# A change to a kernel

A Trainium2 kernel in Tile. Each change is traced through the code before it is run; then its result is given, and at the end why.

## The inputs

From the reference program:

~~~python
D_MODEL = 1024
BATCH = 1
SEQ = 512
DEPTH = 2
POOL_WINDOWS = (2, 4, 8, 16)
POOL_GROUP = 64
POOL_WIDTH = POOL_GROUP * len(POOL_WINDOWS)
ATTN_HEADS = 4
ATTN_HEAD_DIM = 64
ATTN_WIDTH = ATTN_HEADS * ATTN_HEAD_DIM
IDX_HEADS = 8
IDX_DIM = 64
TOPK_MAX = 256
Q_BLOCK = 128
HGRN_HEADS = 4
HGRN_EXPAND = 128
HGRN_HEAD_V = 128
HGRN_KW = HGRN_HEADS * HGRN_EXPAND
HGRN_VW = HGRN_HEADS * HGRN_HEAD_V
HGRN_CHUNK = 64
KEY_MAX = 1.0 - 1e-6
REL_BUCKETS = 32
REL_MAX_DIST = 128
D_FF = 2816
N_SUB = 3
DN_ALPHA = (2 * DEPTH) ** 0.25
DN_BETA = (8 * DEPTH) ** -0.25
LN_EPS = 1e-5
RMS_EPS = 1e-6
MIX_WIDTH = POOL_WIDTH + ATTN_WIDTH + HGRN_VW
MIX_IN_WIDTHS = (POOL_WIDTH, ATTN_WIDTH, ATTN_WIDTH, ATTN_WIDTH, IDX_HEADS * IDX_DIM, IDX_DIM, IDX_HEADS,
                 HGRN_KW, HGRN_KW, HGRN_VW, HGRN_VW, 3 * D_MODEL)
MIX_IN_WIDTH = sum(MIX_IN_WIDTHS)
MIX_SPLITS = tuple(int(s) for s in np.cumsum(MIX_IN_WIDTHS)[:-1])
kernel_name = 'hybrid_pool_dsa_hgrn2_block'
def setup_inputs(seed: int = 0) -> dict:
    key = jax.random.key(seed)
    ks = jax.random.split(key, 16)
    f32 = jnp.float32
    def n(k, shape):
        return jax.random.normal(k, shape, f32)
    x = n(ks[0], (BATCH, SEQ, D_MODEL))
    c = n(ks[1], (BATCH, D_MODEL))
    w_ada = n(ks[2], (DEPTH, D_MODEL, N_SUB * 3 * D_MODEL)) * (0.3 * D_MODEL ** -0.5)
    b_ada = 0.01 * n(ks[3], (DEPTH, N_SUB * 3 * D_MODEL))
    ln_g = 1.0 + 0.02 * n(ks[4], (DEPTH, N_SUB, D_MODEL))
    ln_b = 0.02 * n(ks[5], (DEPTH, N_SUB, D_MODEL))
    ffn_w_in = n(ks[6], (DEPTH, 2, D_MODEL, 2 * D_FF)) * D_MODEL ** -0.5
    ffn_w_out = n(ks[7], (DEPTH, 2, D_FF, D_MODEL)) * (DN_BETA * D_FF ** -0.5)
    mix_w_in = n(ks[8], (DEPTH, D_MODEL, MIX_IN_WIDTH)) * D_MODEL ** -0.5
    pool_w = n(ks[9], (DEPTH, len(POOL_WINDOWS), POOL_GROUP, POOL_GROUP)) * POOL_GROUP ** -0.5
    pool_scale = 1.0 + 0.02 * n(ks[10], (DEPTH, POOL_WIDTH))
    rel_bias = 0.5 * n(ks[11], (REL_BUCKETS, ATTN_HEADS))
    hgrn_lb = 1.0 + 0.1 * n(ks[12], (DEPTH, HGRN_KW))
    hgrn_norm_g = 1.0 + 0.02 * n(ks[13], (DEPTH, HGRN_VW))
    row_scale = jnp.concatenate([jnp.full((POOL_WIDTH,), POOL_WIDTH ** -0.5, f32),
                                 jnp.full((ATTN_WIDTH,), ATTN_WIDTH ** -0.5, f32),
                                 jnp.full((HGRN_VW,), HGRN_VW ** -0.5, f32)])
    w_branch = n(ks[14], (DEPTH, MIX_WIDTH, D_MODEL)) * row_scale[None, :, None]
    w_out = n(ks[15], (DEPTH, D_MODEL, D_MODEL)) * (DN_BETA * D_MODEL ** -0.5)
    return {'x': x, 'c': c, 'w_ada': w_ada, 'b_ada': b_ada, 'ln_g': ln_g, 'ln_b': ln_b,
            'ffn_w_in': ffn_w_in, 'ffn_w_out': ffn_w_out, 'mix_w_in': mix_w_in,
            'pool_w': pool_w, 'pool_scale': pool_scale, 'rel_bias': rel_bias,
            'hgrn_lb': hgrn_lb, 'hgrn_norm_g': hgrn_norm_g, 'w_branch': w_branch, 'w_out': w_out}
def setup_inputs(seed=0):
    import zlib
    import numpy as np
    out = dict(_drawn_inputs(seed))
    spreads = {}
    factors = {'b_ada': 5.652,
     'pool_scale': 8.0,
     'hgrn_lb': 8.0,
     'hgrn_norm_g': 28.593,
     'rel_bias': 3.987}
    for name, (base, spread) in spreads.items():
        noise = np.random.default_rng([zlib.crc32(name.encode()), seed]).standard_normal(out[name].shape)
        drawn = base * np.exp(spread * noise) if base else spread * noise
        out[name] = __import__('jax').numpy.asarray(drawn.astype(out[name].dtype))
    for name, factor in factors.items():
        out[name] = (out[name] * factor).astype(out[name].dtype)
    return out
~~~

## The kernel

This version passes the check below. Parts that the changes do not touch are left out, as marked.

~~~python
import math
from contextlib import ExitStack
import numpy as np
import concourse.bass as bass
import concourse.tile as tile
from concourse import mybir
from concourse._compat import with_exitstack
F32 = mybir.dt.float32
F32R = mybir.dt.float32r
U8 = mybir.dt.uint8
AF = mybir.ActivationFunctionType
ALU = mybir.AluOpType
AX = mybir.AxisListType
P = 128
D = 1024
T = 512
DEPTH = 2
DFF = 2816
KT = D // P
NTOK = T // P
NFF = DFF // P
NH = 4
IH = 8
SLOTS = 71
ALPHA = (2 * DEPTH) ** 0.25
LN_EPS = 1e-5
RMS_EPS = 1e-6
KEY_MAX = 1.0 - 1e-6
IDX_SCALE = (64 ** -0.5) * (8 ** -0.5)
TOPK = 128
HALVES = (slice(0, 64), slice(64, 128))
ADA_EVERY = 17000.0
NEG = -1e30
FAR = -3.0e38
MARK = -3.4e38
BW = 640
C_A, C_Q, C_V, C_QI, C_KI, C_HQ, C_HF, C_HI, C_HG, C_G = 0, 256, 768, 1024, 1536, 1608, 2120, 2632, 3144, 3656
K_ID, K_CM, K_RS, K_RC, K_IW, K_SUM, K_OH = 0, 128, 640, 1152, 1184, 1186, 1314
K_MK = K_OH + BW
K_END = K_MK + P + 3 * 256
def shape_constants():
    k = np.zeros((P, K_END), np.float32)
    p = np.arange(P)
    k[:, K_ID:K_ID + P] = np.eye(P)
    k[:, K_SUM:K_SUM + P] = p[:, None] % 32 == p[None, :] % 32
    k[:, K_CM + 384:K_CM + 512] = np.where(p[None, :] <= p[:, None], 0.0, FAR)
    k[:, K_RS:K_RS + T] = (np.arange(T) % 8 != 0)[None, :]
    for g, w in enumerate((2, 4, 8, 16)):
        r = slice(64 * (g % 2), 64 * (g % 2) + 64)
        k[r, K_RC + 16 * (g // 2):K_RC + 16 * (g // 2) + 16] = 1.0 / np.minimum(np.arange(1, 17), w)
        k[r, K_IW + g // 2] = 1.0 / w
# ... lines 52 to 59 left out
    for n, w in enumerate((8, 16, 32)):
        right = p[(p // w) % 2 == 1]
        lv = (p[:, None] // (2 * w) == right[None, :] // (2 * w)) & ((p[:, None] // w) % 2 == 0)
        m[:, P + 256 * n:P + 256 * (n + 1)] = np.tile(lv, (1, 4))
    return k
class Task:
    def __init__(self, gen, t):
        self.gen, self.t, self.want, self.done = gen, t, None, False
class Pace:
    SLACK = {"V": 2500.0, "S": 2500.0, "G": 4000.0}
    MARGIN = 700.0
    def __init__(self, tc):
        self.tc = tc
        self.clk = {"PE": 0.0, "V": 0.0, "S": 0.0, "G": 0.0}
        self.tasks, self.cur, self.free, self.ticks = [], None, 4, 0
    def cost(self, e, op, n, f32):
        if e == "PE":
            return 147.0 if op == "transpose" else (4.0 * n if f32 else max(n, 256)) / 2.4
        if e == "V":
            return 65.0 + n / (1.92 if op in ("tensor_scalar", "tensor_copy") else 0.96)
        if e == "S":
            return 190.0 + n / 1.4
        return 90.0 + n * (1.0 if op == "tensor_scalar" else 2.2)
    def op(self, e, name, aps, f32, ins):
        n = max(math.prod(a.shape[1:]) for a in aps)
        t0 = self.cur.t if self.cur else self.clk["PE"]
        end = max(self.clk[e], t0) + self.cost(e, name, n, f32)
        self.clk[e] = end
        if self.cur:
            self.cur.t = end + 100.0
            if e == "PE":
                self.tc.keep_in_program_order(ins)
    def spawn(self, gen, delay=0.0):
        task = Task(gen, self.clk["PE"] + delay)
        self.tasks.append(task)
        return task
    def ready(self, task):
        if task.want == "PE":
            return self.clk["PE"] >= task.t + self.MARGIN
        if task.want == "bank":
            return self.free > 0
        if task.want is None:
            return True
        if task.want == "tick":
            return self.ticks > task.seen
        if callable(task.want):
            return task.want()
        return self.clk[task.want] <= self.clk["PE"] + self.SLACK[task.want]
    def step(self, task):
        self.cur = task
        try:
            task.want, task.seen = next(task.gen), self.ticks
        except StopIteration:
            task.done = True
            self.tasks.remove(task)
        self.cur = None
    def tick(self):
        if self.cur is None:
            self.ticks += 1
            for task in list(self.tasks):
                while not task.done and self.ready(task):
                    self.step(task)
    def join(self, *tasks):
        while not all(t.done for t in tasks):
            self.tick()
            if not all(t.done for t in tasks):
                self.clk["PE"] += 200.0
class Paced:
    def __init__(self, pace, eng, name):
        self.pace, self.eng, self.name = pace, eng, name
    def __getattr__(self, op):
        f = getattr(self.eng, op)
        def call(*a, **k):
            ins = f(*a, **k)
            if op != "dma_start":
                out = [k["out"] if "out" in k else a[0]]
                if self.name != "PE":
                    out += [v for v in (*a, *k.values()) if hasattr(v, "shape")]
                self.pace.op(self.name, op, out, self.name == "PE" and a[1].dtype == F32, ins)
            return ins
        return call
@with_exitstack
def kernel_body(
    ctx: ExitStack,
    tc: tile.TileContext,
    x: bass.AP,
    c: bass.AP,
    w_ada: bass.AP,
    b_ada: bass.AP,
    ln_g: bass.AP,
    ln_b: bass.AP,
    ffn_w_in: bass.AP,
    ffn_w_out: bass.AP,
    mix_w_in: bass.AP,
    pool_w: bass.AP,
    pool_scale: bass.AP,
    rel_bias: bass.AP,
    hgrn_lb: bass.AP,
    hgrn_norm_g: bass.AP,
    w_branch: bass.AP,
    w_out: bass.AP,
    consts: bass.AP,
    out: bass.AP,
):
    nc = tc.nc
    pace = Pace(tc)
    V, S, G, PE = (Paced(pace, e, n) for e, n in ((nc.vector, "V"), (nc.scalar, "S"), (nc.gpsimd, "G"), (nc.tensor, "PE")))
    cp = ctx.enter_context(tc.tile_pool(name="cp", bufs=1))
    wp = ctx.enter_context(tc.tile_pool(name="wp", bufs=SLOTS))
    rp = ctx.enter_context(tc.tile_pool(name="rp", bufs=2))
    hp = ctx.enter_context(tc.tile_pool(name="hp", bufs=3))
    sp = ctx.enter_context(tc.tile_pool(name="sp", bufs=8))
    ap = ctx.enter_context(tc.tile_pool(name="ap", bufs=2))
    mp = ctx.enter_context(tc.tile_pool(name="mp", bufs=2))
    pm = ctx.enter_context(tc.tile_pool(name="pm", bufs=4, space=bass.MemoryType.PSUM))
    pq = ctx.enter_context(tc.tile_pool(name="pq", bufs=4, space=bass.MemoryType.PSUM))
    dp = ctx.enter_context(tc.tile_pool(name="dp", bufs=1, space=bass.MemoryType.DRAM))
    def slot(name, dt=F32):
        return wp.tile([P, T], dt, name=name, tag="w")
    def bank(name):
        return pm.tile([P, 512], F32, name=name, tag="mm")
    def sbank(name):
        return pq.tile([P, 512], F32, name=name, tag="sm")
    def claim(name):
        while pace.free == 0:
            yield "bank"
        pace.free -= 1
        return sbank(name)
    def drop():
        pace.free += 1
    def small(w, name):
        return sp.tile([P, w], F32, name=name, tag="s%d" % w)
    kc = cp.tile([P, K_OH], F32, name="kc")
    nc.sync.dma_start(kc[:, 0:P], consts[:, 0:P])
    ident = kc[:, K_ID:K_ID + P]
    cm = kc[:, K_CM:K_CM + T]
    rs_mask = kc[:, K_RS:K_RS + T]
    mk = cp.tile([P, P + 768], U8, name="mk")
    ones = cp.tile([P, 1], F32, name="ones")
    V.memset(ones, 1.0)
    mhalf = cp.tile([P, 4], F32, name="mhalf")
    V.memset(mhalf, -0.5)
    def load_masks():
        nc.sync.dma_start(kc[:, P:K_OH], consts[:, P:K_OH])
        for o in (0, 448):
            mf = slot("mf")
            nc.sync.dma_start(mf[:, 0:448], consts[:, K_MK + o:K_MK + o + 448])
            G.tensor_copy(mk[:, o:o + 448], mf[:, 0:448])
    def rows_T(srcs, n, dst):
        r = slot("rows")
        o = 0
        for ap, m in srcs:
            nc.sync.dma_start(r[o:o + m, 0:P], ap)
            o += m
        ps = sbank("ps_rows")
        PE.transpose(ps[:, 0:n], r[0:n, 0:P], ident[0:n, 0:n])
        V.tensor_copy(dst, ps[:, 0:n])
    parT = cp.tile([P, 28], F32, name="parT")
    rows_T([(c.rearrange("o (r p) -> (o r) p", p=P), 8),
            (pool_scale.rearrange("l (r p) -> (l r) p", p=P), 4),
            (hgrn_norm_g.rearrange("l (r p) -> (l r) p", p=P), 8),
            (hgrn_lb.rearrange("l (r p) -> (l r) p", p=P), 8)], 28, parT)
    condT = cp.tile([P, 8], F32, name="condT")
    S.activation(condT, parT[:, 0:8], AF.Silu)
    psT, ngT, lbT = parT[:, 8:12], parT[:, 12:20], parT[:, 20:28]
    badaT = cp.tile([P, 144], F32, name="badaT")
    for l in range(DEPTH):
        rows_T([(b_ada[l:l + 1].rearrange("l (r p) -> (l r) p", p=P), 72)], 72, badaT[:, 72 * l:72 * l + 72])
    modT = {}
    def load_raw(src, k, w, name):
        r = rp.tile([P, k, w], F32, name=name, tag="raw")
        nc.sync.dma_start(r, src.rearrange("(k p) c -> p k c", p=P))
        return r
    def ada_chunk(l, j, q, red):
        acc = slot("ada_acc")
        c0 = j * 3072 + q * 512
        for kg in range(4):
            r = ap.tile([P, 2, 512], F32, name="ada_raw", tag="ada_raw")
            tc.keep_in_program_order(nc.sync.dma_start(r, w_ada[l, kg * 256:kg * 256 + 256, c0:c0 + 512].rearrange("(k p) c -> p k c", p=P)))
            for k in range(2):
                kk = kg * 2 + k
                yield "V"
                if kk == 0:
                    V.tensor_scalar(acc, r[:, k], condT[:, 0:1], None, op0=ALU.mult)
                else:
                    V.scalar_tensor_tensor(acc, r[:, k], condT[:, kk:kk + 1], acc, op0=ALU.mult, op1=ALU.add)
        tr = slot("ada_tr")
        V.transpose(tr, acc)
        yield "V"
        V.tensor_reduce(red, tr.rearrange("p (b c) -> p b c", c=32), axis=AX.X, op=ALU.add)
    def ada_sum(l, j, q0, n, red):
        if (l, j) not in modT:
            modT[l, j] = mp.tile([P, 24], F32, name="modT", tag="modT", bufs=4)
        pace.cur.t += 14000.0
        yield "PE"
        ps = yield from claim("ps_ada")
        PE.matmul(ps[:, 0:16 * n], kc[:, K_SUM:K_SUM + P], red[:, 0:16 * n], start=True, stop=True)
        o = (l * 3 + j) * 24 + q0 * 4
        sums = ps[:, 0:16 * n].rearrange("p (r g) -> p g r", g=4)
        for g in range(4):
            r = slice(32 * g, 32 * g + 32)
            V.tensor_tensor(modT[l, j][r, q0 * 4:(q0 + n) * 4], sums[r, g], badaT[r, o:o + 4 * n], op=ALU.add)
        drop()
    def gate_bc(l, j):
        g = small(8, "gt")
        V.tensor_scalar(g, modT[l, j][:, 16:24], 0.5, 0.5, op0=ALU.mult, op1=ALU.add)
        yield "PE"
        ps = yield from claim("ps_gt")
        PE.transpose(ps[0:8, 0:P], g, ident)
        row = mp.tile([8, P], F32, name="grow", tag="grow")
        S.activation(row, ps[0:8, 0:P], AF.Copy)
        drop()
        d = dp.tile([1, D], F32, name="gd_%d_%d" % (l, j))
        G.dma_start(d.rearrange("o (r p) -> (o r) p", p=P), row)
        gate_d[l, j] = d
    gate_d, ada_t, ada_at = {}, {}, [0.0]
    def ada(l, j, qs):
        red = mp.tile([P, 64], F32, name="red", tag="red")
        q0 = qs[0]
        for q in qs:
            yield lambda: pace.clk["PE"] >= ada_at[0]
            ada_at[0] = pace.clk["PE"] + ADA_EVERY
            yield from ada_chunk(l, j, q, red[:, (q - q0) * 16:(q - q0) * 16 + 16])
            if q in (3, 5):
                yield from ada_sum(l, j, q0, q + 1 - q0, red)
                q0 = 4
        yield from gate_bc(l, j)
    def bcast(row, name):
        res = []
        for h in range(2):
            b = slot(name)
            nc.sync.dma_start(b, row[:, h * 512:h * 512 + 512].broadcast_to([P, 512]))
            res.append(b)
        return res
    def split(src, shape):
        hi = hp.tile(shape, F32R, name="whi", tag="hi")
        lo = hp.tile(shape, F32R, name="wlo", tag="lo")
        S.activation(hi, src, AF.Copy)
        V.tensor_tensor(lo, src, hi.bitcast(F32), op=ALU.subtract)
        return hi, lo
    def split_slot(src, name):
        hi, lo = slot(name + "h", F32R), slot(name + "l", F32R)
        S.activation(hi, src, AF.Copy)
        V.tensor_tensor(lo, src, hi.bitcast(F32), op=ALU.subtract)
        return hi, lo
    def mm3(ps, st, mv, first, last):
        (sh, sl), (mh, ml) = st, mv
        PE.matmul(ps, sh, mh, start=first, stop=False)
        PE.matmul(ps, sh, ml, start=False, stop=False)
        PE.matmul(ps, sl, mh, start=False, stop=last)
        pace.tick()
    def proj_T(wt, xs, ps, k0=0, nk=KT, tok=slice(0, T)):
        for k in range(k0, k0 + nk):
            mm3(ps, (wt[0][:, k], wt[1][:, k]), (xs[k][0][:, tok], xs[k][1][:, tok]), k == k0, k == k0 + nk - 1)
    def once(f):
        got = []
        def get():
            if not got:
                got.append(f())
            return got[0]
        return get
    def col_units(Wd, c0, n, fns, w=256):
        for o in range(0, n, w):
            r = once(lambda o=o: load_raw(Wd[:, c0 + o:c0 + o + min(w, n - o)], KT, min(w, n - o), "raw"))
            for u in range(0, min(w, n - o), P):
                cw = min(P, n - o - u)
                yield (lambda r=r, u=u, cw=cw: split(r()[:, :, u:u + cw], [P, KT, cw])), fns[(o + u) // P]
    def row_units(pairs, nk, Wd, n, w, consume, tail=4):
        for dh in range(n):
            ps, held = [], []
            for k0 in range(0, nk, 4):
                kn = min(4, nk - k0)
                r = once(lambda k0=k0, kn=kn, dh=dh: load_raw(Wd[k0 * P:(k0 + kn) * P, dh * w:dh * w + w], kn, w, "raw_d"))
                for o in range(0, kn, 2):
                    def mm(wt, kb=k0 + o, dh=dh, ps=ps, held=held):
                        if not ps:
                            ps += [bank("ps_d") for _ in range(NTOK)]
                        held.append((kb, wt))
                        if nk - tail <= kb < nk - 2:
                            return
                        for t in range(NTOK):
                            tt = slice(t * P, t * P + P)
                            for kb_, (hi, lo) in held:
                                for i in range(2):
                                    ah, al = pairs[kb_ + i]
                                    mm3(ps[t][:, 0:w], (ah[:, tt], al[:, tt]), (hi[:, i], lo[:, i]), kb_ + i == 0, kb_ + i == nk - 1)
                            if kb == nk - 2:
                                consume(dh, t, ps[t])
                        held.clear()
                    yield (lambda r=r, o=o: split(r()[:, o:o + 2], [P, 2, w])), mm
    xt = [[None, None] for _ in range(NTOK)]
    def load_x():
        for t in range(NTOK):
            for h in range(2):
                xt[t][h] = slot("x")
                tc.keep_in_program_order(nc.sync.dma_start(xt[t][h], x[0, t * P:t * P + P, h * 512:h * 512 + 512]))
    modT[0, 0] = mp.tile([P, 24], F32, name="modT", tag="modT", bufs=4)
    gb0 = cp.tile([P, 16], F32, name="gb0")
    raw0 = {}
    def load_first(hf):
        for q in (2 + hf, hf):
            for k in range(KT):
                raw0[q, k] = slot("ada0")
                tc.keep_in_program_order(nc.sync.dma_start(raw0[q, k], w_ada[0, k * P:k * P + P, q * 512:q * 512 + 512]))
# ... lines 364 to 386 left out
    lnT = cp.tile([P, 96], F32, name="lnT")
    omlb = cp.tile([P, 8], F32, name="omlb")
# ... lines 389 to 404 left out
    bias_r = dp.tile([NH, BW], F32, name="bias_r")
    bias_d = dp.tile([NH, P * BW], F32, name="bias_d")
    def make_bias():
# ... lines 408 to 410 left out
        rb = mp.tile([32, NH], F32, name="rb", tag="rb", bufs=1)
# ... lines 412 to 423 left out
    def prep_scales(l, j):
        gb = small(16, "gb")
        mod = modT[l, j]
        o = (l * 3 + j - 1) * 8
        V.scalar_tensor_tensor(gb[:, 0:8], mod[:, 8:16], 1.0, lnT[:, o:o + 8], op0=ALU.add, op1=ALU.mult)
        V.scalar_tensor_tensor(gb[:, 8:16], mod[:, 8:16], 1.0, lnT[:, 48 + o:56 + o], op0=ALU.add, op1=ALU.mult)
        V.tensor_tensor(gb[:, 8:16], gb[:, 8:16], mod[:, 0:8], op=ALU.add)
        return gb
    def prep_half(gb, xs, half, ks=range(KT)):
        for k2 in ks[::2]:
# ... lines 434 to 440 left out
            for k in (k2, k2 + 1):
                hm = mp.tile([P, 256], F32, name="hm", tag="hm", bufs=4)
# ... lines 443 to 453 left out
    def begin_next(l, j, half):
        l, j = (l, j + 1) if j < 2 else (l + 1, 0)
        if l == DEPTH:
            return
        if half == 0:
            if (l, j) in ada_t:
                pace.join(ada_t[l, j])
            xs = [(slot("xh", F32R), slot("xl", F32R)) for _ in range(KT)]
            nxt[l, j] = [xs, prep_scales(l, j)]
        xs, gb = nxt[l, j][0:2]
        nxt[l, j].append(pace.spawn(prep_half(gb, xs, half), max(0.0, max(pace.clk["V"], pace.clk["G"]) - pace.clk["PE"])))
    def entry(l, j, xs, units, evict):
        ws, pss = [], []
        def first(wt, i):
            if i == 0:
                xs.extend(nxt[l, j][0])
                pace.join(nxt[l, j][2])
            ws.append(wt)
            pss.append(bank("ps_e"))
            m = wt[0].shape[2]
            proj_T(wt, xs, pss[i][0:m, 0:256], tok=slice(0, 256))
            if i == len(units) - 1:
                pace.join(nxt[l, j][3])
                for n, w in enumerate(ws):
                    m = w[0].shape[2]
                    proj_T(w, xs, pss[n][0:m, 256:512], tok=slice(256, 512))
                    evict(n, pss[n])
                affine(l if j else l - 1, j - 1 if j else 2)
        for i, (sp_, _) in enumerate(units):
            yield sp_, (lambda wt, i=i: first(wt, i))
    def entry0(xs, units, evict):
        ada_first(0)
        ws, pss = [units[0][0]()], [bank("ps_e") for _ in units]
# ... lines 487 to 504 left out
    def affine(l, j):
        gr = bcast(ln_g[l, j:j + 1], "lng")
        br = bcast(ln_b[l, j:j + 1], "lnb")
        for t in range(NTOK):
            for h in range(2):
                G.tensor_tensor(xt[t][h], xt[t][h], gr[h], op=ALU.mult)
                G.tensor_tensor(xt[t][h], xt[t][h], br[h], op=ALU.add)
    def finish(t, mv, rstd, gr, br):
        nb = small(1, "nb")
        V.scalar_tensor_tensor(nb, mv[:, 0:1], -1.0, rstd, op0=ALU.mult, op1=ALU.mult)
        a, b = xt[t]
        S.activation(b, b, AF.Identity, scale=rstd, bias=nb)
        G.tensor_tensor(b, b, gr[1], op=ALU.mult)
        V.scalar_tensor_tensor(a, a, mv[:, 0:1], gr[0], op0=ALU.subtract, op1=ALU.mult)
        V.scalar_tensor_tensor(a, a, rstd, br[0], op0=ALU.mult, op1=ALU.add)
        (V if t == NTOK - 1 else G).tensor_tensor(b, b, br[1], op=ALU.add)
        for h in range(2):
            nc.sync.dma_start(out[0, t * P:t * P + P, h * 512:h * 512 + 512], xt[t][h])
    def residual_norm(l, j):
        stats, gate, fin = {}, [], []
        final = l == DEPTH - 1 and j == 2
        def consume(dh, t, ps):
            if not gate:
                gate.extend(bcast(gate_d.pop((l, j)), "gate"))
            if t not in stats:
                stats[t] = mp.tile([P, 2, 6], F32, name="stats", tag="stats", bufs=4)
# ... lines 531 to 533 left out
            V.tensor_tensor(tmp, ps, gate[dh], op=ALU.mult)
            V.scalar_tensor_tensor(xt[t][dh], xt[t][dh], ALPHA, tmp, op0=ALU.mult, op1=ALU.add)
            V.bn_stats(out=stats[t][:, dh, :], in_=xt[t][dh])
            if dh == 1:
                mv = small(2, "mv")
                V.bn_aggr(out=mv, in_=stats[t])
                rstd = small(1, "rstd")
                G.tensor_scalar(rstd, mv[:, 1:2], LN_EPS, None, op0=ALU.add)
                G.tensor_tensor(rstd, rstd, mhalf[:, 0:1], op=ALU.pow)
                if final:
                    finish(t, mv, rstd, *fin)
                    return
                for h in range(2):
                    V.tensor_scalar(xt[t][h], xt[t][h], mv[:, 0:1], rstd, op0=ALU.subtract, op1=ALU.mult)
                if t % 2:
                    begin_next(l, j, t // 2)
        return consume
    def ffn(l, f, background):
        j = 2 * f
        xs, hT, gate_ps = [], [], {}
        W1, W2 = ffn_w_in[l, f], ffn_w_out[l, f]
        def evict(n, ps):
            if n == 0:
                background()
            if n % 2 == 0:
                gate_ps[n // 2] = ps
                return
            s = slot("s")
            S.activation(s, gate_ps.pop(n // 2), AF.Silu)
            V.tensor_tensor(s, s, ps, op=ALU.mult)
            hT.append(split_slot(s, "h"))
        def run(n):
            def mm(wt):
                ps = bank("ps_f")
                proj_T(wt, xs, ps)
                evict(n, ps)
            return mm
        units = []
        for i in range(0, NFF, 2):
            g = list(col_units(W1, i * P, 256, (run(2 * i), run(2 * i + 2))))
            u = list(col_units(W1, DFF + i * P, 256, (run(2 * i + 1), run(2 * i + 3))))
            units += [g[0], u[0], g[1], u[1]]
        if l + j:
            yield from entry(l, j, xs, units[0:3], evict)
        else:
            entry0(xs, units[0:3], evict)
        yield from units[3:]
        yield from row_units(hT, NFF, W2, 2, 512, residual_norm(l, j), 6 if l == DEPTH - 1 and f else 4)
    def mixer(l):
        xs = []
        W = mix_w_in[l]
        st = {}
        kiT, qiT, qkT, iv, hq, ya, yb, yc = [], [], [], [], {}, [], [], []
        tasks = {}
        def run(fn):
            def mm(wt):
                ps = bank("ps_m")
                m = wt[0].shape[2]
                proj_T(wt, xs, ps[0:m])
                fn(ps)
            return mm
        def take_ki(ps):
            wi, kh, kl = slot("wi"), slot("kih", F32R), slot("kil", F32R)
            S.activation(wi[64:72], ps[64:72], AF.Copy)
            for r in HALVES:
                S.activation(kh[r], ps[0:64], AF.Copy)
            for r in HALVES:
                V.tensor_tensor(kl[r], ps[0:64], kh[0:64].bitcast(F32), op=ALU.subtract)
            kiT.extend((wi, kh, kl))
            st["wiN"] = mp.tile([P, NTOK, IH], F32, name="wiN", tag="wiN")
        def take_qi(ps):
            for o, r in enumerate(HALVES):
                q = slot("qiT", F32R)
                S.activation(q[r], ps[r], AF.Copy)
                V.tensor_tensor(q[HALVES[1 - o]], ps[r], q[r].bitcast(F32), op=ALU.subtract)
                qiT.append(q)
            if len(qiT) == IH:
                tasks["idx"] = pace.spawn(indexer(st, *kiT, qiT), 600.0)
        def take_qk(n, ps):
            q = slot("qkT")
            S.activation(q, ps, AF.Copy, scale=0.125 if n < 2 else 1.0)
            qkT.append(q)
        def take_v(dh, t, ps):
            if t == 0:
                st["v"] = [slot("vN"), slot("vN2")]
            S.activation(st["v"][t // 2][:, (t % 2) * 256:(t % 2) * 256 + 256], ps[:, 0:256], AF.Copy)
        def take_i(dh, t, ps):
            v = slot("iv")
            S.activation(v, ps, AF.Copy)
            iv.append(v)
        def take_h(kind, h, ps):
            o = slot("hproj")
            S.activation(o, ps, AF.Sigmoid if kind == "f" else AF.Silu, scale=-1.0 if kind == "f" else 1.0)
            hq[kind, h] = o
            if kind == "f":
                tasks[h] = pace.spawn(hgrn_head(l, h, hq["q", h], o, hq["g", h], iv, yc), 600.0)
        def take_a(g2, ps):
            a = slot("a")
            S.activation(a, ps, AF.Copy)
            tasks["a", g2] = pace.spawn(pool_branch(l, g2, a, ya), 600.0)
            if g2 == 1:
                tasks["att"] = pace.spawn(attention(l, qkT, st, tasks["idx"], yb))
        gates = {}
        def take_g(d, b, ps):
            g = slot("gate")
            S.activation(g, ps, AF.Tanh, scale=0.5)
            gates[d, b] = g
        merged, ys = [], []
        def branch(d):
            def mm(wt):
                if not ys:
                    pace.join(*tasks.values())
                    ys.extend(ya + yb + [y for _, y in sorted(yc, key=lambda y: y[0])])
                m = None
                for b, (k0, nk) in enumerate(((0, 2), (2, 2), (4, 4))):
                    ps = bank("ps_br")
                    proj_T(wt, ys, ps, k0=k0, nk=nk)
                    g = gates.pop((d, b))
                    V.scalar_tensor_tensor(g, g, 1.0, ps, op0=ALU.add, op1=ALU.mult)
                    if m is not None:
                        G.tensor_tensor(g, g, m, op=ALU.add)
                    m = g
                merged.append(split_slot(m, "mg"))
            return mm
        def gate_units(i):
            for b in range(3):
                yield from col_units(W, C_G + b * D + i * 256, 256,
                                     [run(lambda ps, d=2 * i + o, b=b: take_g(d, b, ps)) for o in range(2)])
        first = list(col_units(W, C_KI, 72, [None])) + list(col_units(W, C_QI, 512, [run(take_qi)] * 4))
        yield from entry(l, 1, xs, first[0:3], lambda n, ps: take_ki(ps) if n == 0 else take_qi(ps))
        yield from first[3:]
        yield from col_units(W, C_Q, 512, [run(lambda ps, n=n: take_qk(n, ps)) for n in range(4)])
        yield from row_units(xs, KT, W[:, C_V:C_V + 256], 1, 256, take_v)
        yield from row_units(xs, KT, W[:, C_HI:C_HI + 512], 1, 512, take_i)
        for h2 in range(2):
            for kind, base in (("q", C_HQ), ("g", C_HG), ("f", C_HF)):
                yield from col_units(W, base + h2 * 256, 256,
                                     [run(lambda ps, kind=kind, h=2 * h2 + o: take_h(kind, h, ps)) for o in range(2)])
        yield from col_units(W, C_A, 256, [run(lambda ps, g2=g2: take_a(g2, ps)) for g2 in range(2)])
        yield from gate_units(0)
        yield from gate_units(1)
        for i in range(4):
            yield from col_units(w_branch[l], i * 256, 256, [branch(2 * i), branch(2 * i + 1)])
            if i + 2 < 4:
                yield from gate_units(i + 2)
        yield from row_units(merged, KT, w_out[l], 2, 512, residual_norm(l, 1))
    def indexer(st, wi, kh, kl, qiT):
        t0 = pace.cur.t
        yield "PE"
        ps = yield from claim("ps_wi")
        for t in range(NTOK):
            PE.transpose(ps[:, t * IH:t * IH + IH], wi[64:72, t * P:t * P + P], ident[64:72, 64:72])
        V.tensor_scalar(st["wiN"].rearrange("p t h -> p (t h)"), ps[:, 0:NTOK * IH], IDX_SCALE, None, op0=ALU.mult)
        drop()
        sel = st["sel"] = [slot("sel") for _ in range(NTOK)]
        V.tensor_scalar(sel[0][:, 0:P], cm[:, T - P:T], 0.0, NEG, op0=ALU.is_lt, op1=ALU.mult)
        for b in range(1, NTOK):
            w = (b + 1) * P
            sc = sel[b]
            for h in range(IH):
                hs = HALVES[h % 2]
                pace.cur.t = t0
                yield "V"
                yield "PE"
                ps = yield from claim("ps_sc")
                PE.matmul(ps[:, 0:w], qiT[h][:, b * P:b * P + P], kh[:, 0:w], start=True, stop=False)
                PE.matmul(ps[:, 0:w], qiT[h][hs, b * P:b * P + P], kl[hs, 0:w], start=False, stop=True)
                r = slot("relu")
                S.activation(r[:, 0:w], ps[:, 0:w], AF.Relu)
                drop()
                V.scalar_tensor_tensor(sc[:, 0:w], r[:, 0:w], st["wiN"][:, b, h:h + 1], cm[:, T - w:T] if h == 0 else sc[:, 0:w],
                                       op0=ALU.mult, op1=ALU.add)
        for r in range(TOPK // 8):
            for b in range(1, NTOK):
                w = (b + 1) * P
                yield "V"
                m8 = small(8, "m8")
                V.max(out=m8, in_=sel[b][:, 0:w])
                V.match_replace(out=sel[b][:, 0:w], in_to_replace=m8, in_values=sel[b][:, 0:w], imm_value=MARK)
        for b in range(1, NTOK):
            w = (b + 1) * P
            V.tensor_scalar(sel[b][:, 0:w], sel[b][:, 0:w], MARK, NEG, op0=ALU.is_gt, op1=ALU.mult)
    def hgrn_head(l, h, qf, sg, sgate, iv, yc):
        om = omlb[:, 4 * l + h:4 * l + h + 1]
        A = slot("lf")
        yield "V"
        V.tensor_scalar(A, sg, om, KEY_MAX, op0=ALU.mult, op1=ALU.min)
        S.activation(A, A, AF.Ln, scale=-1.0, bias=1.0)
        key = sg
        G.tensor_scalar(key, sg, om, None, op0=ALU.mult)
        yield "V"
        V.tensor_tensor_scan(A, rs_mask, A, 0.0, op0=ALU.mult, op1=ALU.add)
        A3 = A.rearrange("p (b e) -> p b e", e=8)
        Eq, Ek, Pd, Sd = slot("Eq"), slot("Ek"), slot("Pd"), slot("Sd")
        bc = [P, T // 8, 8]
        G.tensor_tensor(Eq.rearrange("p (b e) -> p b e", e=8), A3, A3[:, :, 3:4].broadcast_to(bc), op=ALU.subtract)
        S.activation(Ek, Eq, AF.Exp, scale=-1.0)
        S.activation(Eq, Eq, AF.Exp)
        yield "V"
        V.tensor_tensor(Eq, Eq, qf, op=ALU.mult)
        V.tensor_tensor(Ek, Ek, key, op=ALU.mult)
        G.tensor_tensor(Sd.rearrange("p (b e) -> p b e", e=8), A3[:, :, 7:8].broadcast_to(bc), A3, op=ALU.subtract)
        S.activation(Sd, Sd, AF.Exp)
        S.activation(Pd, A, AF.Exp)
# ... lines 738 to 740 left out
        ps = yield from claim("ps_b")
        for c in range(4):
            cs = slice(c * P, c * P + P)
            PE.matmul(ps[:, cs], Ek[:, cs], Eq[:, cs], start=True, stop=True)
        s4 = sT.rearrange("p (c t) -> p c t", c=4)
        V.copy_predicated(s4, mk[:, 0:P].rearrange("p (o t) -> p o t", o=1).broadcast_to([P, 4, P]), ps.rearrange("p (c t) -> p c t", c=4))
        drop()
        def halves(a, m):
            return a.rearrange("p (b two m) -> p b two m", two=2, m=m)
        for n, m in enumerate((8, 16, 32, 64)):
            yield "V"
            kk, qq = slot("kk"), slot("qq")
# ... lines 753 to 766 left out
            if m < 64:
                V.copy_predicated(dst, mk[:, P + 256 * n:P + 256 * n + 256].rearrange("p (b m) -> p b m", m=m), src)
            else:
                V.tensor_copy(dst[0:64], src[0:64])
            drop()
# ... lines 772 to 776 left out
        ps = yield from claim("ps_kt")
        for c in range(3):
            PE.transpose(ps[:, c * P:c * P + P], kS[:, c * P:c * P + P], ident)
        kT = slot("kT")
        S.activation(kT[:, 0:384], ps[:, 0:384], AF.Copy)
        drop()
        yield "PE"
        ps = yield from claim("ps_st")
        hv = slice(h * P, h * P + P)
        for c in range(3):
            PE.matmul(ps[:, c * P:c * P + P], kT[:, c * P:c * P + P], iv[c][:, hv], start=True, stop=True)
        st = slot("st")
        V.tensor_copy(st[:, 0:P], ps[:, 0:P])
        for c in (1, 2):
            V.scalar_tensor_tensor(st[:, c * P:c * P + P], st[:, c * P - P:c * P], Pd[:, c * P + 127:c * P + 128],
                                   ps[:, c * P:c * P + P], op0=ALU.mult, op1=ALU.add)
        drop()
        yield "PE"
        po = yield from claim("ps_o")
        for c in range(4):
            cs = slice(c * P, c * P + P)
            PE.matmul(po[:, cs], sT[:, cs], iv[c][:, hv], start=True, stop=(c == 0))
            if c:
                PE.matmul(po[:, cs], qP[:, cs], st[:, c * P - P:c * P], start=False, stop=True)
        sq = slot("sq")
        S.activation(sq, po, AF.Square)
        ss = small(4, "ss")
        V.tensor_reduce(ss, sq.rearrange("p (c v) -> p c v", c=4), axis=AX.X, op=ALU.add)
        G.tensor_scalar(ss, ss, 1.0 / P, RMS_EPS, op0=ALU.mult, op1=ALU.add)
        G.tensor_tensor(ss, ss, mhalf, op=ALU.pow)
        on = slot("on")
# ... lines 808 to 811 left out
        ps = yield from claim("ps_y")
# ... lines 813 to 816 left out
        drop()
        yc.append((h, split_slot(y, "yc")))
    def pool_branch(l, g2, a, ya):
        s = a
        for sh in (1, 2, 4, 8)[:2 + 2 * g2]:
            yield "G"
            last = sh == (2, 8)[g2]
            r = slice(64, 128) if last else slice(0, 128)
            s2 = slot("asum")
            if last:
                G.tensor_copy(s2[0:64], s[0:64])
            G.tensor_copy(s2[r, 0:sh], s[r, 0:sh])
            G.tensor_tensor(s2[r, sh:T], s[r, sh:T], s[r, 0:T - sh], op=ALU.add)
            s = s2
        d = slot("d")
        yield "V"
        V.tensor_tensor(d[:, 0:16], s[:, 0:16], kc[:, K_RC + 16 * g2:K_RC + 16 * g2 + 16], op=ALU.mult)
        V.tensor_tensor(d[:, 0:16], d[:, 0:16], a[:, 0:16], op=ALU.subtract)
        V.scalar_tensor_tensor(d[:, 16:T], s[:, 16:T], kc[:, K_IW + g2:K_IW + g2 + 1], a[:, 16:T], op0=ALU.mult, op1=ALU.subtract)
        pw = mp.tile([P, P], F32, name="pw", tag="pw")
        G.memset(pw, 0.0)
        for o in range(2):
            nc.sync.dma_start(pw[64 * o:64 * o + 64, 64 * o:64 * o + 64], pool_w[l, 2 * g2 + o])
        pace.cur.t += 3000.0
        yield "PE"
        pp = yield from claim("ps_pool")
        PE.matmul(pp, pw, d, start=True, stop=True)
        y = slot("yap")
        S.activation(y, pp, AF.Copy, scale=psT[:, 2 * l + g2:2 * l + g2 + 1])
        drop()
        ya.append(split_slot(y, "ya"))
    def attention(l, qkT, st, idx, yb):
        yield lambda: idx.done
        t0 = max(pace.clk["V"], pace.clk["PE"]) + 500.0
        sel, vN = st["sel"], st["v"]
        bt = []
        for h in range(NH):
            b = slot("bt")
            nc.sync.dma_start(b, bias_d[h][127:127 + P * (BW - 1)].rearrange("(p f) -> p f", f=BW - 1)[:, 0:512])
            bt.append(b)
        yt = [slot("yb"), slot("yb2")]
        def block(b):
            pace.cur.t = t0
            w = (b + 1) * P
            po = yield from claim("ps_ao")
            sums = small(4, "sums")
            for h in range(NH):
                hs = slice((h % 2) * 64, (h % 2) * 64 + 64)
                yield "G"
                lg = slot("lg")
                G.tensor_tensor(lg[:, 0:w], bt[h][:, T - w:T], sel[b][:, 0:w], op=ALU.add)
                yield "V"
                yield "PE"
                ps = yield from claim("ps_at")
                PE.matmul(ps[:, 0:w], qkT[h // 2][hs, b * P:b * P + P], qkT[2 + h // 2][hs, 0:w], start=True, stop=True)
                mx = small(1, "amx")
                V.tensor_tensor_reduce(lg[:, 0:w], ps[:, 0:w], lg[:, 0:w], 1.0, -3.4e38, ALU.add, ALU.max, accum_out=mx)
                drop()
                V.tensor_scalar(mx, mx, -1.0, None, op0=ALU.mult)
                S.activation(lg[:, 0:w], lg[:, 0:w], AF.Exp, bias=mx, accum_out=sums[:, h:h + 1])
                yield "PE"
                pt = yield from claim("ps_pt")
                for jj in range(b + 1):
                    PE.transpose(pt[:, jj * P:jj * P + P], lg[:, jj * P:jj * P + P], ident)
                pT = slot("pT")
                S.activation(pT[:, 0:w], pt[:, 0:w], AF.Copy)
                drop()
                yield "PE"
                for jj in range(b + 1):
                    PE.matmul(po[:, h * 64:h * 64 + 64], pT[:, jj * P:jj * P + P],
                              vN[jj // 2][:, (jj % 2) * 256 + h * 64:(jj % 2) * 256 + h * 64 + 64], start=(jj == 0), stop=(jj == b))
            V.reciprocal(sums, sums)
            on = slot("aon")
            V.tensor_tensor(on[:, 0:256].rearrange("p (h e) -> p h e", h=4), po[:, 0:256].rearrange("p (h e) -> p h e", h=4),
                            sums.rearrange("p (h o) -> p h o", o=1).broadcast_to([P, 4, 64]), op=ALU.mult)
            drop()
            yield "PE"
            pt = yield from claim("ps_ot")
            for h2 in range(2):
                PE.transpose(pt[:, h2 * P:h2 * P + P], on[:, h2 * P:h2 * P + P], ident)
            for h2 in range(2):
                S.activation(yt[h2][:, b * P:b * P + P], pt[:, h2 * P:h2 * P + P], AF.Copy)
            drop()
        pair = []
        for b in range(NTOK):
            pair.append(pace.spawn(block(b)))
            yield lambda: sum(not p.done for p in pair) < 2
        yield lambda: all(p.done for p in pair)
        yb.extend(split_slot(yt[h2], "yb") for h2 in range(2))
    def background(l, f):
        def go():
            if f == 0:
                def chain():
                    if l == 0:
                        yield from ada(0, 0, (4, 5))
                        yield from make_bias()
                    yield from ada(l, 1, range(6))
                ada_t[l, 1] = pace.spawn(chain())
                def after():
                    yield lambda: ada_t[l, 1].done
                    yield from ada(l, 2, range(6))
                ada_t[l, 2] = pace.spawn(after())
            elif l + 1 < DEPTH:
                ada_t[l + 1, 0] = pace.spawn(ada(l + 1, 0, range(6)))
        return go
    def trunk():
        for l in range(DEPTH):
            yield from ffn(l, 0, background(l, 0))
            yield from mixer(l)
            yield from ffn(l, 1, background(l, 1))
    held = None
    for sp_, mm in trunk():
        wt = sp_() if sp_ else None
        if held:
            held[1](held[0])
        held = (wt, mm)
    held[1](held[0])
_INS = ['x', 'c', 'w_ada', 'b_ada', 'ln_g', 'ln_b', 'ffn_w_in', 'ffn_w_out', 'mix_w_in', 'pool_w', 'pool_scale',
        'rel_bias', 'hgrn_lb', 'hgrn_norm_g', 'w_branch', 'w_out']
_OUTS = [((1, 512, 1024), 'float32')]
def kernel(**inputs):
    import concourse.bacc as _bacc
    from concourse.bass_utils import run_bass_kernel_spmd as _run
    nc = _bacc.Bacc("TRN2", target_bir_lowering=False, num_devices=1)
    arrays, args = {}, []
    for name in _INS:
        arrays[f"in_{name}_dram"] = np.ascontiguousarray(inputs[name])
    arrays["in_consts_dram"] = shape_constants()
    for name, a in arrays.items():
        args.append(nc.dram_tensor(name, a.shape, mybir.dt.from_np(a.dtype), kind="ExternalInput").ap())
    for i, (shape, dtype) in enumerate(_OUTS):
        dt = mybir.dt.from_np(np.dtype(dtype))
        args.append(nc.dram_tensor(f"out_{i}_dram", shape, dt, kind="ExternalOutput").ap())
# ... lines 950 to 955 left out
~~~

## The check

Each version is built for the chip and then run in the instruction-level simulator with its race detector on. The run must end, and the outputs must be finite and agree with the reference within bounds. A version can fail by a data race, a semaphore race, a deadlock, NaN or inf, wrong values, a read of memory that it has not written, or a refusal by the build. The simulator fills memory that was never written with NaN and refuses most reads of bytes that still belong to an earlier tile. Tile gives a tile its slot at its first write; tiles of one tag take their slots in the order in which the code first writes them, while other ready work may be reordered; a deadlock over slots is found when the kernel is built.

## Change 1, to the kernel above

~~~diff
--- before.py
+++ after.py
@@ -583,7 +583,7 @@
         xs = []
         W = mix_w_in[l]
         st = {}
-        kiT, qiT, qkT, iv, hq, ya, yb, yc = [], [], [], [], {}, [], [], []
+        kiT, qiT, qT, kT, iv, hq, ya, yb, yc = [], [], [], [], [], {}, [], [], []
         tasks = {}
         def run(fn):
             def mm(wt):
@@ -610,9 +610,20 @@
             if len(qiT) == IH:
                 tasks["idx"] = pace.spawn(indexer(st, *kiT, qiT), 600.0)
         def take_qk(n, ps):
-            q = slot("qkT")
-            S.activation(q, ps, AF.Copy, scale=0.125 if n < 2 else 1.0)
-            qkT.append(q)
+            if n < 2:
+                for o, r in enumerate(HALVES):
+                    q = slot("qT", F32R)
+                    S.activation(q[r], ps[r], AF.Copy, scale=0.125)
+                    V.scalar_tensor_tensor(q[HALVES[1 - o]], ps[r], 0.125, q[r].bitcast(F32), op0=ALU.mult, op1=ALU.subtract)
+                    qT.append(q)
+                return
+            kl = slot("kl", F32R)
+            for r in HALVES:
+                kh = slot("kh", F32R)
+                for r2 in HALVES:
+                    S.activation(kh[r2], ps[r], AF.Copy)
+                V.tensor_tensor(kl[r], ps[r], kh[r].bitcast(F32), op=ALU.subtract)
+                kT.append((kh, kl))
         def take_v(dh, t, ps):
             if t == 0:
                 st["v"] = [slot("vN"), slot("vN2")]
@@ -632,7 +643,7 @@
             S.activation(a, ps, AF.Copy)
             tasks["a", g2] = pace.spawn(pool_branch(l, g2, a, ya), 600.0)
             if g2 == 1:
-                tasks["att"] = pace.spawn(attention(l, qkT, st, tasks["idx"], yb))
+                tasks["att"] = pace.spawn(attention(l, qT, kT, st, tasks["idx"], yb))
         gates = {}
         def take_g(d, b, ps):
             g = slot("gate")
@@ -845,7 +856,7 @@
         S.activation(y, pp, AF.Copy, scale=psT[:, 2 * l + g2:2 * l + g2 + 1])
         drop()
         ya.append(split_slot(y, "ya"))
-    def attention(l, qkT, st, idx, yb):
+    def attention(l, qT, kT, st, idx, yb):
         yield lambda: idx.done
         t0 = max(pace.clk["V"], pace.clk["PE"]) + 500.0
         sel, vN = st["sel"], st["v"]
@@ -861,14 +872,15 @@
             po = yield from claim("ps_ao")
             sums = small(4, "sums")
             for h in range(NH):
-                hs = slice((h % 2) * 64, (h % 2) * 64 + 64)
+                hs = HALVES[h % 2]
                 yield "G"
                 lg = slot("lg")
                 G.tensor_tensor(lg[:, 0:w], bt[h][:, T - w:T], sel[b][:, 0:w], op=ALU.add)
                 yield "V"
                 yield "PE"
                 ps = yield from claim("ps_at")
-                PE.matmul(ps[:, 0:w], qkT[h // 2][hs, b * P:b * P + P], qkT[2 + h // 2][hs, 0:w], start=True, stop=True)
+                PE.matmul(ps[:, 0:w], qT[h][:, b * P:b * P + P], kT[h][0][:, 0:w], start=True, stop=False)
+                PE.matmul(ps[:, 0:w], qT[h][hs, b * P:b * P + P], kT[h][1][hs, 0:w], start=False, stop=True)
                 mx = small(1, "amx")
                 V.tensor_tensor_reduce(lg[:, 0:w], ps[:, 0:w], lg[:, 0:w], 1.0, -3.4e38, ALU.add, ALU.max, accum_out=mx)
                 drop()
~~~

### Trace

1. The hunks, in order.
- Name list: `qkT` becomes `qT` and `kT`. Nine names face nine values, with `{}` in `hq`'s place.
- `take_qk`: for n of 0 and 1 it fills two `qT` tiles in F32R. For n of 2 and 3 it fills one `kl` and two `kh`. All come from tag "w", 2048 bytes per partition, with `SLOTS = 71`.
- `take_a` and the `attention` signature pass both lists.
- `hs = HALVES[h % 2]` gives the same slices as before.
- The logits matmul becomes two F32R matmuls into the same bank `ps_at`.

2. Do the head indices match? For n=0, o=0 gives qT[0] and o=1 gives qT[1]; n=1 gives qT[2] and qT[3]. For n=2 the two halves give kT[0] and kT[1], and n=3 gives kT[2] and kT[3]. `col_units` calls them in the order 0, 1, 2, 3 through `fns[(o + u) // P]`. Head h sits in half h % 2, so `qT[h]` and `kT[h]` pair correctly.

3. Is every partition written before it is read? `q[r]` receives hi and `q[HALVES[1 - o]]` receives lo, so all 128 partitions are covered. `kh[r2]` is written for both halves. `kl[r]` is written for r = 0:64 and then 64:128, one shared tile for two heads. The reads are `qT[h][:, ...]`, `kT[h][0][:, 0:w]` and `kT[h][1][hs, 0:w]`. All are covered, which closes a NaN read.

4. Is the arithmetic right? For h=1, partitions 64:128 of `qT[1]` hold hi(q/8) and partitions 0:64 hold q/8 - hi. `kh` holds hi(k) in both halves, so the K=128 matmul gives (qhi + qlo)·khi. The second matmul gives qhi·klo on 64:128. Only lo·lo is missing. The vector form computes (ps*0.125) - hi, and 0.125 is a power of two, so it matches the scaled hi. The values hold.

5. Are the operands legal? `scalar_tensor_tensor` reads `ps[r]` from PSUM and `q[r]` from SBUF, so it has one PSUM tensor and one SBUF tensor. The Trainium skill's PSUM page allows at most one tensor input from PSUM. The output goes to SBUF, in the other half. `take_qi` already makes that shift with a subtraction. The second matmul has both operands at the same partitions `hs`. For b=0 the moving width is 128, and `cost` models such widths as 256 columns of time. That is a matter of speed; the Trainium skill gives no minimum width.

6. Does the accumulation pair hold? The first matmul has `start=True` over [:, 0:w], the second `start=False, stop=True` over the same columns. No yield stands between them, and `claim` gives the bank to this task alone. The skill's PSUM page says matmuls complete in program order. `po` is another bank. `tensor_tensor_reduce` depends on both matmuls through the tile, so no race appears.

7. Can first-write order break within `take_qk`? `kl` is named before `kh`, but it is first written after the first `kh`, which depends only on `ps`. The first `kh` does not wait on `kl`, so this closes.

8. What does the slot demand become? The old form kept 4 tiles from C_Q to the end of attention. The new one keeps 4 + 2 + 4 = 10, so 6 more of the 71 are held throughout that span. A tile whose first write comes in code order while 71 others have later uses can never get a slot.

9. Is the limit near elsewhere? At the end of an FFN, `hT` holds 22 × 2 = 44, `xt` 8, the new `xs` 16, one or two gate tiles and a temporary: 70 or 71. That explains the constant but does not touch this span. The mixer needs its own count.

10. Mixer count when `attention` starts, after the two `take_a` units: `xt` 8 and `xs` 16, the latter held to `gate_units(3)`, make 24. `sel` 4, `vN` 2, `bt` 4 and `yt` 2 make 12. Block pairs hold `lg` and `pT`, 2 to 4. Query and key tiles were 4 and are now 10. The subtotal is 42 to 44 before and 48 to 50 after.

11. What else is alive there? `iv` is 4 until the last head. Finished heads 0 and 1 leave `yc` at 4. The pool branches hold `a`, `asum`, `d` or their `ya` pairs, about 4 to 6. Heads 2 and 3 were spawned by the last `take_h` units, two and three units before attention. Each starts with 3 projections, then `A, Eq, Ek, Pd, Sd`, `sT`, and `kk, qq` per level, 8 to 11 at its widest and about 5 later. With two heads in their later part this adds 10, giving roughly 64 to 68 before and 70 to 74 after. With wide heads the old sum would itself pass 71, so the passing code must be at a narrower moment.

12. The later moment: all gates evicted puts 12 in `gates`. If `attention` still runs then, 24 + 12 + 12 + 4 + `yc` 8 + `ya` 4 gives 64 before the query and key tiles, so 68 before and 74 after. Is attention that late? Its blocks run two at a time, and each head needs one G, one V and three PE yields, several microseconds each. It is spawned before 12 gate units of about 5.1 µs each. It may finish near the middle of the gates, with about 6 held, which gives 68. This moment may be safe; step 11's is the tighter one.

13. Earlier, during top-k with heads 0 and 1: 24 + 10 + `vN` 2 + `iv` 4 + `sel` 4 = 44. Two heads at 11 give 66, and the next projections `q` and `g` for h2=1 add up to 4, so 70. If the indexer's score loop is still open, 8 `qiT`, `kh` and `kl` come on top, but those scores should end well before. This moment too is within one or two slots of 71.

14. Does more background work add to this? `ada(l, 1)` and `ada(l, 2)` are spawned in the first FFN, 14 chunks at 17 µs or fewer, and should end before the mixer. No slots from them are added. Parts of `hgrn_head` (its lines near 738, 753 and 772) are left out, so the exact peak cannot be formed.

15. Weighing. The precision split, halves, banks and engine operands all close. The open fault is six more long-lived tiles in tag "w" with `SLOTS` unchanged, at moments estimated at 70 to 74 of 71. If the peak exceeds 71, first writes wait on releases that come later in code order, and the build should report the slot cycle. The forecast leans to a deadlock, with a real chance that the heads have drained far enough for a pass.

Verdict before the run: it deadlocks (chance of passing: 42 in 100).

### Result

The version deadlocked.

~~~text
DeadlockException: Deadlock detected!
Tile pw_14072 (needed by I-14073, InstMemset from kernel.py::133) is waiting for a slot of tag 'pw' (without tag= or offset=, a tile's tag is its name) of pool 'mp' (bufs=2); all of that tag's slots are held by pw_13842, pw_5010.
Tile st_4888 (needed by I-4889, InstTensorCopy from kernel.py::133) is waiting for a slot of tag 'w' of pool 'wp' (bufs=71); all of that tag's slots are held by Pd_4349, Pd_4598, Pd_4679, Sd_4599, Sd_4680, a_4787, asum_4851, bt_4825, bt_4827, bt_4829, bt_4831, hproj_4180, hproj_4225, hproj_4360, hproj_4412, hproj_4455, hproj_4512, hproj_4579, hproj_4653, iv_3992, iv_4012, iv_4032, iv_4055, kh_3686, kh_3690, kh_3735, kh_3739, kk_4860, kk_4875, kl_3685, kl_3734, qP_4758, qT_3595, qT_3598, qT_3641, qT_3644, qq_4861, qq_4876, sT_4410, sT_4648, sT_4769, sel_3422, sel_3423, sel_3424, sel_3425, vN2_3 [cut]
Tile raw_5601 (needed by I-5602, InstDMACopy from kernel.py::231) is waiting for a slot of tag 'raw' (without tag= or offset=, a tile's tag is its name) of pool 'rp' (bufs=2); all of that tag's slots are held by raw_5320, raw_5448.
Tile ps_m_5168 (needed by I-5169, InstMatmult from kernel.py::133) is waiting for a slot of tag 'mm' of pool 'pm' (bufs=4); all of that tag's slots are held by ps_m_4793, ps_m_4903, ps_m_5020, ps_m_5091.
Tile whi_5380 (needed by I-5382, InstActivation from kernel.py::133) is waiting for a slot of tag 'hi' of pool 'hp' (bufs=3); all of that tag's slots are held by whi_5087, whi_5164, whi_5322.
If the tiles on a line above must be live at the same time, raise bufs= for their tag or give some of them another tag.
  line 962, in kernel: with tile.TileContext(nc) as tc:
~~~

## Trying a fix

Steps 8 and 11 found this. `st_4888` waits while tag "w" holds all 71, among them four `qT`, four `kh`, two `kl` and four `bt`; the message is cut inside the `vN2` entry. A repair must free at least the six added slots once attention starts.

~~~diff
--- before.py
+++ after.py
@@ -619,10 +619,10 @@
                 return
             kl = slot("kl", F32R)
-            for r in HALVES:
-                kh = slot("kh", F32R)
+            kp = ap.tile([P, 2, T], F32R, name="kp", tag="ada_raw")
+            for o, r in enumerate(HALVES):
                 for r2 in HALVES:
-                    S.activation(kh[r2], ps[r], AF.Copy)
-                V.tensor_tensor(kl[r], ps[r], kh[r].bitcast(F32), op=ALU.subtract)
-                kT.append((kh, kl))
+                    S.activation(kp[r2, o], ps[r], AF.Copy)
+                V.tensor_tensor(kl[r], ps[r], kp[r, o].bitcast(F32), op=ALU.subtract)
+                kT.append((kp[:, o], kl))
         def take_v(dh, t, ps):
             if t == 0:
@@ -861,9 +861,4 @@
         t0 = max(pace.clk["V"], pace.clk["PE"]) + 500.0
         sel, vN = st["sel"], st["v"]
-        bt = []
-        for h in range(NH):
-            b = slot("bt")
-            nc.sync.dma_start(b, bias_d[h][127:127 + P * (BW - 1)].rearrange("(p f) -> p f", f=BW - 1)[:, 0:512])
-            bt.append(b)
         yt = [slot("yb"), slot("yb2")]
         def block(b):
@@ -876,5 +871,6 @@
                 yield "G"
                 lg = slot("lg")
-                G.tensor_tensor(lg[:, 0:w], bt[h][:, T - w:T], sel[b][:, 0:w], op=ALU.add)
+                nc.sync.dma_start(lg[:, 0:w], bias_d[h][127:127 + P * (BW - 1)].rearrange("(p f) -> p f", f=BW - 1)[:, T - w:T])
+                G.tensor_tensor(lg[:, 0:w], lg[:, 0:w], sel[b][:, 0:w], op=ALU.add)
                 yield "V"
                 yield "PE"
~~~

The four `kh` move into the two existing `ada_raw` buffers, and the bias goes straight into `lg`, so four `bt` vanish. Against the passing kernel, tag "w" gains two tiles before attention and loses two during it; SBUF size is unchanged. The new risk is an `ada` chunk still running while `kp` holds both buffers; 14 chunks at 17 µs should end within the first FFN. The two matmuls keep their values, so a pass is likely. Chance of passing: 83 in 100.

The patched version passed the check.

The pass confirms that fewer tag "w" tiles cure the fault; the version was not run on a chip. The `kp` and `bt` hunks ran together, so neither is proven alone. "must free at least the six added slots" is unproven: the message shows `st_4888` waiting, not how many slots suffice. The patch reloads the bias per block, 16 loads per layer instead of 4, and `kp` occupies both `ada_raw` buffers until attention is done with them.

## Why change 1 failed

A first write for which its tag has no free slot waits for a release. It deadlocks when every such release needs that write, or a later first write of the tag, to come first. `hgrn_head` needs `st` before it can finish and release its inputs, so waiting there closes the cycle. Before the change, with two query and two key tiles in `qkT`, the build found no such cycle with `SLOTS = 71`.

On a chip. The build stops while the instructions are being ordered, so no program exists and nothing reaches a chip.

The trace in hindsight. Step 8 decided it, with its growth from 4 tiles to 10. Its "can never get a slot" is too strict: later uses that do not depend on the waiting write may be ordered before it and free a slot. Steps 10 and 11 chose the right moment, with `bt` held and heads open, but from estimates.

Step 11 is false in "Finished heads 0 and 1": three `sT` tiles are held, one per head, so at least one of heads 0 and 1 was unfinished. Step 10 does not fit the failing moment in "Block pairs hold `lg` and `pT`, 2 to 4": the alphabetical list shows neither name between its neighbours. The list prints 45 whole names before the cut; `vN` 2, `xt` 8 and `xs` 16 bring it to 71. So the 2 `yt` of step 10 and the `yc` and `ya` tiles of step 11 held no slots yet. Step 14 is false in "at 17 µs or fewer": `ADA_EVERY` is a minimum spacing. Its conclusion holds for this moment, since no `ada_` tile is listed, and the patched version, which lends the `ada_raw` buffers to the keys, passed.

Steps 11 and 13 rested on left-out `hgrn_head` lines, and step 9's account of the constant was a guess. The failing result settles the doubt whether the peak exceeds 71.

To carry over. When a change adds long-lived tiles to a shared tag, add them to the live count while the neighbouring background tasks are still open, and do not assume that those tasks have finished. Where the count passes the slots, ask whether some held tile can be released without the waiting first write or a later one of the tag.
